# A change to a kernel

A Trainium2 kernel in Tile. Each change is traced through the code before it is run; then its result is given, and at the end why.

## The inputs

From the reference program:

~~~python
D_MODEL = 1024
BATCH = 1
SEQ = 256
DEPTH = 1
DEC_BATCH = 8
DEC_SEQ = 4
PAST_LEN = 2048
PAGE_SIZE = 128
N_META = 16
D_FF = 2816
CONV_A_WIDTH = 3
D_CONV_A = D_MODEL
SSM_EXPAND = 2
D_SSM = SSM_EXPAND * D_MODEL
SSM_HEAD_DIM = 64
SSM_HEADS = D_SSM // SSM_HEAD_DIM
SSM_GROUPS = 4
HEADS_PER_GROUP = SSM_HEADS // SSM_GROUPS
SSM_STATE = 128
SSM_CONV_WIDTH = 4
SSM_CHUNK = 128
D_XBC = D_SSM + 2 * SSM_GROUPS * SSM_STATE
PROJ_SPLITS = (D_CONV_A, D_CONV_A, D_CONV_A, D_SSM, D_XBC, SSM_HEADS, D_MODEL, D_MODEL)
D_IN_PROJ = 3 * D_CONV_A + D_SSM + D_XBC + SSM_HEADS + 2 * D_MODEL
EPS = 1e-6
kernel_name = "hybrid_shortconv_ssd_macaron_step"
_first_inputs = setup_inputs
_narrow_inputs = setup_inputs
~~~

## The kernel

This version passes the check below. Parts that the changes do not touch are left out, as marked.

~~~python
from contextlib import ExitStack
import numpy as np
import concourse.bass as bass
import concourse.tile as tile
from concourse import mybir
from concourse._compat import with_exitstack
F32 = mybir.dt.float32
F32R = mybir.dt.float32r
AF = mybir.ActivationFunctionType
ALU = mybir.AluOpType
P = 128
D = 1024
DC = D // P
FF = 2816
FC = FF // P
NM = 16
NP = 256
NB = 8
NT = 4
S0 = NM + NP
T = S0 + NB * NT
TM = T - NM
H = 32
HD = 64
G = 4
XC = 16
XBC = XC + 2 * G
EPS = 1e-6
UT = 8
V_N1, V_NM, V_N2, V_NF = 0, 8, 16, 24
V_CW = 32
V_CB = V_CW + 4 * XBC
V_AW = V_CB + XBC
V_DS = V_AW + 3 * DC
V_SN = V_DS + XC
# ... lines 36 to 38 left out
C_ID, C_TRI, C_GT, C_ONE, C_GTM, C_ONEM, C_GTS, C_TRIS, C_BM, C_MC = (
    0, 128, 256, 384, 512, 640, 768, 896, 928, 936)
NCONST = 938
def program():
# ... lines 43 to 59 left out
    run([("x", order[0]), ("x", order[1])], DC)
    for m in order[2:]:
        run([("x", m)], DC)
    run([("dt", 0)], DC)
    for m in range(XC):
        run([("x", m)], DC)
    for m in range(DC):
        for ph in ("ac", "ah", "ab"):
            run([(ph, m)], DC)
    for m in range(DC):
        run([("ga", m)], DC)
        run([("ya", m)], DC)
    for m in range(DC):
        run([("z", 2 * m)], DC)
        run([("z", 2 * m + 1)], DC)
        run([("gb", m)], DC)
    run([("yb", 0), ("yb", 1)], XC)
    for m in range(2, DC):
        run([("yb", m)], XC)
    run([("wo", 0), ("wo", 1)], DC)
    for m in range(2, DC):
        run([("wo", m)], DC)
# ... lines 82 to 84 left out
TILES = [e for e in PROGRAM if e[0] == "mm"]
NU = (len(TILES) + UT - 1) // UT
@with_exitstack
def tile_step(ctx: ExitStack, tc: tile.TileContext, wst: bass.AP, xT: bass.AP, vec: bass.AP,
              con: bass.AP, hist: bass.AP, hista: bass.AP, h0t: bass.AP, h0n: bass.AP,
              o_y: bass.AP, o_ca: bass.AP, o_cs: bass.AP, o_hp: bass.AP, o_hs: bass.AP):
    nc = tc.nc
    ctx.enter_context(tc.manual_schedule())
    te, act, dve, pool = nc.tensor, nc.scalar, nc.vector, nc.gpsimd
# ... lines 94 to 100 stand in the diff
        return st, st.enter_context(tc.tile_pool(name=name, bufs=1, side=side, reuse_waits="tile"))
    h_st, hp = opened("right", "hp1")
    h = hp.tile([P, DC, T], F32, name="h")
# ... lines 104 to 115 stand in the diff
        return V[:, c:c + 1]
# ... lines 117 to 127 stand in the diff
        while state["split"] < min(NU, upto):
            u = state["split"]
            w_dma(u + 1)
# ... lines 131 to 138 stand in the diff
    side = []
    clock = {"t": 0, "i": 0}
    def after(n, fn):
        due.append((clock["t"] + n, fn))
    def run_due(force=False):
        while True:
            ready = [d for d in due if force or d[0] <= clock["t"]]
            if not ready:
                return
            d = min(ready, key=lambda q: q[0])
            due.remove(d)
            d[1]()
    def side_step():
        while side:
            gen = side.pop(0)
            try:
                next(gen)
                side.append(gen)
# ... lines 157 to 167 left out
    def drive(ph_stop=None, m_stop=None):
        i = clock["i"]
        while i < len(PROGRAM):
# ... lines 171 to 173 left out
            if e[0] == "mm":
                _, ph, m, k, first, last = e
                t = clock["t"]
                u, s = divmod(t, UT)
                if s == 0:
                    w_dma(u + LD)
                    w_split(u + LS)
                c0, c1 = spans[ph]
                if first:
                    ps_t[ph, m] = psm.tile([P, 512], F32, name=f"ps_{ph}{m}", tag="m")
                o = ps_t[ph, m][:, :c1 - c0]
# ... lines 185 to 187 left out
                te.matmul(o, lhsT=wh, rhs=xh, start=first, stop=False)
                te.matmul(o, lhsT=wh, rhs=xl, start=False, stop=False)
                te.matmul(o, lhsT=wl, rhs=xh, start=False, stop=last)
                clock["t"] = t + 1
                run_due()
                if wanted["every"] and clock["t"] % wanted["every"] == 0:
                    side_step()
            else:
                _, ph, m = e
                c0, c1 = spans[ph]
# ... lines 198 to 217 stand in the diff
                                 op0=ALU.mult, op1=ALU.subtract)
    class Norm:
        def __init__(self, name, v0, c0, pl, split=True):
            self.name, self.v, self.c0, self.n, self.pl = name, v0, c0, T - c0, pl
            self.split = split
            self.r = rr[:, :self.n]
            self.acc = pl.tile([P, self.n], F32, name=name + "_acc", tag="nacc")
            if split:
                self.raw = [pl.tile([P, DC, self.n], F32R, name=name + q, tag="nraw" + q) for q in "hl"]
        def chunk(self, k):
# ... lines 228 to 250 stand in the diff
            return [q[:, k, c0:] for q in un]
    def ffn(i, norm, fp, hook):
        c0, n, nraw = norm.c0, norm.n, 2
        spans.update({"g" + i: (c0, T), "u" + i: (c0, T), "d" + i: (c0, T)})
        hh = fp.tile([P, FC, n], F32R, name="hh" + i)
        hl = fp.tile([P, FC, n], F32R, name="hl" + i)
        sg = {}
        def ev_g(j, ps):
            s = fp.tile([P, n], F32, name=f"sg{i}_{j}", tag="sg", bufs=2)
            if j < nraw:
                q = fp.tile([P, n], F32, name=f"sgr{i}_{j}", tag="hid", bufs=2)
                dve.tensor_tensor(out=q, in0=ps, in1=norm.r, op=ALU.mult)
                act.activation(s, q, AF.Silu)
            else:
                act.activation(s, ps, AF.Silu)
            sg[j] = s
        def ev_u(j, ps):
            s = sg.pop(j)
            q = fp.tile([P, n], F32, name=f"hid{i}_{j}", tag="hid", bufs=2)
            dve.tensor_tensor(out=q, in0=ps, in1=s, op=ALU.mult)
            if j < nraw:
                dve.tensor_tensor(out=q, in0=q, in1=norm.r, op=ALU.mult)
            act.activation(hh[:, j, :], q, AF.Copy)
            dve.tensor_tensor(out=hl[:, j, :], in0=q, in1=hh[:, j, :].bitcast(F32), op=ALU.subtract)
        def ev_d(m, ps):
            dve.scalar_tensor_tensor(out=h[:, m, c0:], in0=ps, scalar=0.5, in1=h[:, m, c0:],
                                     op0=ALU.mult, op1=ALU.add)
            hook(m)
# ... lines 279 to 292 stand in the diff
    drive("x")
    f_st.close()
    mix_st, mp = opened("left", "mix")
# ... lines 296 to 302 stand in the diff
    ocs = xp.tile([P, XBC, NB + 1, 3], F32, name="ocs")
    oca = mp.tile([P, DC, NB + 1, 2], F32, name="oca")
    pool.dma_start(hs_t, hist)
    pool.dma_start(ha_t, hista)
    for t in cb:
        pool.memset(t[:, 0:3], 0.0)
    ya = [mp.tile([P, DC, TM], F32R, name="ya" + q) for q in "hl"]
    yas = mp.tile([P, DC, TM], F32, name="yas")
    nraw = 4
    xorder = [e[2] for e in PROGRAM if e[0] == "ev" and e[1] == "x"]
    xpos = {m: i for i, m in enumerate(xorder)}
    CW = 3 + S0 + NB * 7
    CN = CW - 3
    AW = 2 + NP + NB * 6
    AN = AW - 2
    def blocks(t, a, w):
        return t[:, a:a + NB * w].rearrange("p (b w) -> p b w", w=w)
    def tails(t, a, w, keep):
# ... lines 321 to 327 stand in the diff
            dve.tensor_tensor(out=sb[:, :, 3:7], in0=blocks(ps, S0, NT), in1=blocks(nmx.r, S0, NT),
                              op=ALU.mult)
        else:
            act.activation(b[:, 3:3 + S0], ps[:, 0:S0], AF.Copy)
# ... lines 332 to 346 stand in the diff
        act.activation(t, ps, AF.Copy)
        acs[m] = t
    def ev_ah(m, ps):
        b = ab[m % 2]
        t = acs.pop(m)
        sb = blocks(b, 2 + NP, 6)
        pool.tensor_copy(sb[:, :, 0:2], ha_t[:, m])
        dve.tensor_tensor(out=b[:, 0:2 + NP], in0=ps[:, 0:2 + NP], in1=t[:, 0:2 + NP], op=ALU.mult)
        dve.tensor_tensor(out=sb[:, :, 2:6], in0=blocks(ps, 2 + NP, NT), in1=blocks(t, 2 + NP, NT), op=ALU.mult)
        pool.tensor_copy(oca[:, m], tails(b, NP, 6, 2))
        c = mp.tile([P, AW], F32, name=f"cva{m}", tag="cv", bufs=2)
        w = [vcol(V_AW + 3 * m + q) for q in range(3)]
        dve.tensor_scalar(out=c[:, :AN], in0=b[:, 0:AN], scalar1=w[0], scalar2=None, op0=ALU.mult)
        for q in range(1, 3):
            dve.scalar_tensor_tensor(out=c[:, :AN], in0=b[:, q:q + AN], scalar=w[q], in1=c[:, :AN],
                                     op0=ALU.mult, op1=ALU.add)
        acs[m] = c
    def ev_ab(m, ps):
        c = acs.pop(m)
        t = mp.tile([P, TM], F32, name=f"yat{m}", tag="act", bufs=2)
        dve.tensor_tensor(out=t[:, 0:NP], in0=ps[:, 0:NP], in1=c[:, 0:NP], op=ALU.mult)
        dve.tensor_tensor(out=blocks(t, NP, NT), in0=blocks(ps, NP, NT),
                          in1=blocks(c, 2 + NP, 6)[:, :, 0:NT], op=ALU.mult)
        act.activation(ya[0][:, m, :], t, AF.Copy)
        dve.tensor_tensor(out=ya[1][:, m, :], in0=t, in1=ya[0][:, m, :].bitcast(F32), op=ALU.subtract)
    gt = {}
    def ev_gate(pl, key):
        def ev(m, ps):
            t = pl.tile([P, TM], F32, name=f"{key}{m}", tag="act" if key == "ga" else "gb", bufs=2 if key == "ga" else DC)
            act.activation(t, ps, AF.Tanh, scale=0.5)
            gt[key, m] = t
        return ev
    def ev_ya(m, ps):
        dve.scalar_tensor_tensor(out=yas[:, m, :], in0=gt.pop(("ga", m)), scalar=1.0, in1=ps,
                                 op0=ALU.add, op1=ALU.mult)
    dt_box = {}
    handlers.update({"x": ev_x, "ac": ev_ac, "ah": ev_ah, "ab": ev_ab, "ga": ev_gate(mp, "ga"), "ya": ev_ya})
    handlers["dt"] = lambda m, ps: dt_box["fn"](ps)
    spans.update({"x": (0, T), "dt": (0, T), "ac": (NM - 2, T), "ah": (NM - 2, T), "ab": (NM, T),
                  "ga": (NM, T), "ya": (NM, T), "z": (NM, T), "gb": (NM, T), "yb": (NM, T), "wo": (NM, T)})
# ... lines 387 to 391 left out
    drive("x", xorder[nraw])
    run_due(True)
    hd = dram.tile([P, DC, T], F32, name="hd")
    pool.dma_start(hd, h)
    raw_st.close()
    h_st.close()
# ... lines 398 to 403 stand in the diff
    side += [ssd.prompt(), ssd.sample()]
    wanted["every"] = 2
    drive("z")
    wanted["every"] = 0
    flush_side()
    pool.dma_start(o_ca, oca)
    ssd_st.close()
    h_st, hp = opened("right", "hp2")
    h = hp.tile([P, DC, T], F32, name="h2")
    pool.dma_start(h, hd)
    yn_st, yp = opened("right", "yn")
# ... lines 415 to 421 stand in the diff
        q = yp.tile([P, TM], F32, name=f"ysq{m}", tag="ysq", bufs=4)
        act.activation(q, y, AF.Square)
        g, j = divmod(m, XC // G)
        if j == 0:
            gsq[g] = q
        elif j < 3:
            pool.tensor_tensor(out=gsq[g], in0=gsq[g], in1=q, op=ALU.add)
# ... lines 429 to 442 stand in the diff
    handlers.update({"z": ev_z, "gb": ev_gate(yp, "gb"), "yb": ev_yb})
    operands["yb"] = lambda m, k: (yn[0][:, k, :], yn[1][:, k, :])
    operands["wo"] = operands["ya"]
    drive("wo")
    run_due(True)
    yn_st.close()
    raw_st, rawp = opened("right", "raw2")
    n2 = Norm("n2", V_N2, NM, rawp)
    def ev_wo(m, ps):
        dve.tensor_tensor(out=h[:, m, NM:], in0=ps, in1=h[:, m, NM:], op=ALU.add)
        n2.chunk(m)
    handlers["wo"] = ev_wo
    drive("g2")
    n2.begin(6)
    mix_st.close()
    f_st, fp = opened("left", "f2")
# ... lines 459 to 465 stand in the diff
                                 op0=ALU.mult, op1=ALU.mult)
        nc.sync.dma_start(o_y[:, m, :], o)
    f_st.close()
    raw_st.close()
    h_st.close()
class Scan:
    def __init__(self, tc, pss, dram, xs, V, K, h0t, h0n, o_hp, o_hs):
        self.nc, self.pss, self.dram = tc.nc, pss, dram
        self.xs, self.V, self.K = xs, V, K
        self.h0t, self.h0n, self.o_hp, self.o_hs = h0t, h0n, o_hp, o_hs
        self.n = 0
    def ps(self, tag="s", bufs=None):
        self.n += 1
        return self.pss.tile([P, 512], F32, name=f"sps{self.n}", tag=tag, bufs=bufs)
    def t(self, name, shape, bufs=1, dt=F32, tag=None):
        self.n += 1
        return self.sp.tile(shape, dt, name=f"{name}_{self.n}", tag=tag or name, bufs=bufs)
    def steps(self, psd, xp, mp):
        nc, V, K = self.nc, self.V, self.K
        te, act, dve, pool = nc.tensor, nc.scalar, nc.vector, nc.gpsimd
        x, e, s, q = (xp.tile([P, T], F32, name="dt" + i) for i in "xesq")
        st = mp.tile([P, T], F32, name="dtst")
        an = mp.tile([P, 1], F32, name="an")
        dve.tensor_scalar(out=x, in0=psd, scalar1=V[:, V_DTB:V_DTB + 1], scalar2=None, op0=ALU.add)
        dve.scalar_tensor_tensor(out=e, in0=x, scalar=-1.0, in1=x, op0=ALU.mult, op1=ALU.min)
        act.activation(e, e, AF.Exp)
        act.activation(an, V[:, V_AL:V_AL + 1], AF.Exp)
        dve.tensor_scalar(out=s, in0=e, scalar1=2.0, scalar2=None, op0=ALU.add)
        dve.reciprocal(q, s)
# ... lines 495 to 497 left out
        for c in (13, 11, 9, 7, 5, 3):
            dve.scalar_tensor_tensor(out=q, in0=q, scalar=1.0 / c, in1=e, op0=ALU.add, op1=ALU.mult)
# ... lines 500 to 505 left out
    def setup(self):
        nc, K = self.nc, self.K
        te, act, dve, pool = nc.tensor, nc.scalar, nc.vector, nc.gpsimd
        st = self.st
        ident = K[:, C_ID:C_ID + P]
# ... lines 511 to 514 left out
        for i in range(4):
            src = st[:, i * P - (P - NM) * (i > 0):][:, :P] if i < 3 else rep
            te.transpose(p[:, i * P:(i + 1) * P], src, ident)
        self.dt = dt = self.t("dtt", [P, 4, H])
        self.da = da = self.t("dta", [P, 4, H])
        pv = p.rearrange("p (i c) -> p i c", i=4)
        dve.tensor_copy(dt, pv[:, :, 0:H])
        act.activation(da, pv[:, :, 64:64 + H], AF.Copy)
        yield
        p = self.ps()
        pv = p[:, 0:7 * H].rearrange("p (i c) -> p i c", c=H)
        te.matmul(pv[:, 0], lhsT=K[:, C_GTM:C_GTM + P], rhs=da[:, 0], start=True, stop=True)
        te.matmul(pv[:, 1], lhsT=K[:, C_GT:C_GT + P], rhs=da[:, 1], start=True, stop=True)
        te.matmul(pv[:, 2], lhsT=K[:, C_GT:C_GT + P], rhs=da[:, 2], start=True, stop=True)
        te.matmul(pv[:, 3], lhsT=K[0:32, C_GTS:C_GTS + P], rhs=da[0:32, 3], start=True, stop=True)
        te.matmul(pv[:, 4], lhsT=K[:, C_ONEM:C_ONEM + P], rhs=da[:, 0], start=True, stop=True)
        te.matmul(pv[:, 5], lhsT=K[:, C_ONE:C_ONE + P], rhs=da[:, 1], start=True, stop=True)
        te.matmul(pv[:, 6], lhsT=K[:, C_ONE:C_ONE + P], rhs=da[:, 2], start=True, stop=True)
        er = self.t("er", [P, 7, H])
        act.activation(er, pv, AF.Exp)
        self.etot = er[:, 4:7]
        self.dtr = self.t("dtr", [P, 4, H])
        dve.tensor_tensor(out=self.dtr, in0=dt, in1=er[:, 0:4], op=ALU.mult)
        dve.tensor_scalar(out=self.dtr[:, 0], in0=self.dtr[:, 0], scalar1=K[:, C_MC:C_MC + 1],
                          scalar2=None, op0=ALU.mult)
        yield
        p = self.ps()
        self.cum = self.t("cum", [P, 3, H])
        for i in (1, 2):
            te.matmul(p[:, i * H:(i + 1) * H], lhsT=K[:, C_TRI:C_TRI + P], rhs=da[:, i], start=True, stop=True)
        te.matmul(p[0:32, 3 * H:4 * H], lhsT=K[0:32, C_TRIS:C_TRIS + 32], rhs=da[0:32, 3], start=True, stop=True)
        for i in (1, 2):
            te.matmul(p[0:32, P * i:P * (i + 1)], lhsT=da[:, i], rhs=K[:, C_TRI:C_TRI + P], start=True, stop=True)
        te.matmul(p[0:32, 3 * P:3 * P + 32], lhsT=da[0:32, 3], rhs=K[0:32, C_TRIS:C_TRIS + 32],
                  start=True, stop=True)
        dve.tensor_copy(self.cum[:, 0:2], p[:, H:3 * H].rearrange("p (i c) -> p i c", c=H))
        dve.tensor_copy(self.cum[0:32, 2], p[0:32, 3 * H:4 * H])
        ct = self.t("cumt", [32, 2 * P + 32])
        act.activation(ct, p[0:32, P:3 * P + 32], AF.Copy)
        self.cd = self.dram.tile([H, 2 * P], F32, name="cumd")
        self.cds = self.dram.tile([H, 32], F32, name="cumds")
        pool.dma_start(self.cd, ct[:, 0:2 * P])
        pool.dma_start(self.cds, ct[:, 2 * P:])
        yield
    def prompt(self):
        nc, K, V, xs = self.nc, self.K, self.V, self.xs
        te, act, dve, pool = nc.tensor, nc.scalar, nc.vector, nc.gpsimd
# ... lines 562 to 598 stand in the diff
                    te.transpose(p[:, (2 * (i - 1) + j) * P:(2 * (i - 1) + j + 1) * P],
                                 xs[:, 2 * hg + j, seg0[i]:seg0[i] + P], ident)
            pv = p.rearrange("p (c h d) -> p c h d", c=2, h=4)
            dve.tensor_tensor(out=xd, in0=pv, op=ALU.mult,
                              in1=self.dt[:, 1:3, hs].unsqueeze(3).to_broadcast([P, 2, 4, HD]))
            dve.tensor_tensor(out=xr[:, 1:3], in0=pv, op=ALU.mult,
                              in1=self.dtr[:, 1:3, hs].unsqueeze(3).to_broadcast([P, 2, 4, HD]))
            yield
            p = self.ps()
            for j in range(2):
                te.transpose(p[:, j * P:(j + 1) * P], xs[:, 2 * hg + j, 0:P], ident)
# ... lines 610 to 628 stand in the diff
                o = p[:, i * 2 * P:(i + 1) * 2 * P] if i < 2 else p2[:, 0:2 * P]
                te.matmul(o, lhsT=bt[:, i], rhs=xr[:, i].rearrange("p h d -> p (h d)"), start=True, stop=True)
            act.activation(hm, p[:, 0:2 * P].rearrange("p (h d) -> p h d", h=4), AF.Copy)
            prev = hm
            for i, o in ((1, h1), (2, hf)):
                src = p[:, 2 * P:] if i == 1 else p2[:, 0:2 * P]
                dve.tensor_tensor(out=o, in0=prev, op=ALU.mult,
                                  in1=self.etot[:, i, hs].unsqueeze(2).to_broadcast([P, 4, HD]))
# ... lines 637 to 662 stand in the diff
            dve.tensor_tensor(out=t1, in0=py.rearrange("p (j t) -> p j t", j=2), in1=t1, op=ALU.add)
            for j in range(2):
                y = xs[:, 2 * hg + j, NM:S0]
                m = V_DS + 2 * hg + j
# ... lines 667 to 672 stand in the diff
        te, act, dve, pool = nc.tensor, nc.scalar, nc.vector, nc.gpsimd
        ident = K[:, C_ID:C_ID + P]
        NS = NB * NT
        while not self.ready:
            yield
        hts, hns = {}, {}
        def load(c):
            if c < XC:
                hts[c] = self.t("h0t", [P, NB, P], bufs=2)
                pool.dma_start(hts[c], self.h0t[c])
                hns[c] = self.t("h0n", [P, NB, P], bufs=2)
                pool.dma_start(hns[c], self.h0n[c])
        acb = self.t("acbs", [NS, H, NS], tag="h0o", bufs=2)
        pool.dma_start(acb, self.cds.partition_broadcast(NS))
        p = self.ps()
        for g in range(G):
            te.matmul(p[0:NS, g * NS:(g + 1) * NS], lhsT=xs[:, XC + g, S0:T], rhs=xs[:, XC + G + g, S0:T],
                      start=True, stop=True)
        cbs = self.t("cbs", [NS, G, NS])
        tri = K[0:NS, C_TRIS:C_TRIS + NS].unsqueeze(1).to_broadcast([NS, G, NS])
        dve.tensor_tensor(out=cbs, in0=p[0:NS, 0:G * NS].rearrange("p (g t) -> p g t", g=G), in1=tri, op=ALU.mult)
        yield
        load(0)
        dve.tensor_tensor(out=acb, in0=acb, in1=self.cum[0:NS, 2].unsqueeze(2).to_broadcast([NS, H, NS]),
                          op=ALU.subtract)
        dve.tensor_scalar(out=acb, in0=acb, scalar1=0.0, scalar2=None, op0=ALU.min)
        act.activation(acb, acb, AF.Exp)
        yield
        for g in range(G):
            a = acb[:, 8 * g:8 * g + 8]
            dve.tensor_tensor(out=a, in0=a, in1=cbs[:, g].unsqueeze(1).to_broadcast([NS, 8, NS]), op=ALU.mult)
        load(1)
        yield
        def four(c0):
            r = self.t("rep", [P, 4, 4, NS], bufs=2, tag="tmp")
            src = xs[:, c0:c0 + 4, S0:T].unsqueeze(2).to_broadcast([P, 4, 4, NS])
# ... lines 709 to 711 left out
        rep = four(XC)
        for g in range(G):
            te.transpose(p[:, g * P:(g + 1) * P], rep[:, g], ident)
        bs = self.t("bs", [P, G, P], dt=F32R)
        pv = p.rearrange("p (g n) -> p g n", g=G)
        act.activation(bs, pv, AF.Copy)
        for a in (32, 96):
# ... lines 719 to 725 stand in the diff
            rep = four(4 * g)
            for j in range(4):
                te.transpose(p[:, j * P:(j + 1) * P], rep[:, j], ident)
            pv = p.rearrange("p (h d) -> p h d", h=8)
            hs = slice(8 * g, 8 * g + 8)
            xt = self.t("xdts", [NS, 8, HD], tag="xdts")
            dve.tensor_tensor(out=xt, in0=pv[0:NS], op=ALU.mult,
                              in1=self.dt[0:NS, 3, hs].unsqueeze(2).to_broadcast([NS, 8, HD]))
            xr = self.t("xrs", [P, 8, HD], bufs=2, tag="tmp")
            dve.tensor_tensor(out=xr, in0=pv, op=ALU.mult,
                              in1=self.dtr[:, 3, hs].unsqueeze(2).to_broadcast([P, 8, HD]))
            xf = xr.rearrange("p h d -> p (h d)")
# ... lines 738 to 750 stand in the diff
            dve.tensor_copy(lt, self.da[0:NS, 3, 8 * g:8 * g + 8].unsqueeze(2).to_broadcast([NS, 8, HD]))
            for j in range(4):
                c = 4 * g + j
                te.matmul(p[:, c * NS:(c + 1) * NS], lhsT=lt[:, 2 * j:2 * j + 2].rearrange("p h d -> p (h d)"),
                          rhs=K[0:NS, C_TRIS:C_TRIS + NS], start=True, stop=True)
# ... lines 756 to 762 stand in the diff
                bm = self.t("bm", [P, NB, P], dt=F32R)
                dve.tensor_tensor(out=bm, in0=bs[:, g].bitcast(F32).unsqueeze(1).to_broadcast([P, NB, P]),
# ... lines 765 to 773 stand in the diff
                te.matmul(p, lhsT=xst[:, g, (c % 4) * P:(c % 4 + 1) * P],
                          rhs=bm[:, 4 * q:4 * q + 4].rearrange("p b n -> p (b n)"), start=True, stop=True)
                for i in range(4):
                    b = 4 * q + i
                    dve.scalar_tensor_tensor(out=ho[:, b], in0=hn[:, b],
                                             scalar=ec[:, c, NT * b + NT - 1:NT * b + NT],
                                             in1=p[:, i * P:(i + 1) * P], op0=ALU.mult, op1=ALU.add)
                yield
# ... lines 782 to 792 stand in the diff
    from concourse.bass_utils import run_bass_kernel_spmd
    a = {k: np.asarray(v) for k, v in inputs.items()}
    f = np.float32
    def chan(v, width=1):
        v = v.reshape(width, -1, P)
        return v.transpose(2, 1, 0).reshape(P, -1)
    w_in = a["w_in"][0]
    o = np.cumsum([0, D, D, D, 2048, 3072, H, D, D])
# ... lines 801 to 806 left out
    wst = np.zeros((NU, P, UT, P), f)
    for t, (_, ph, m, k, _, _) in enumerate(TILES):
        wst[t // UT, :, t % UT] = mats[ph][k * P:(k + 1) * P, m * P:(m + 1) * P]
    x = np.concatenate([a["meta_tokens"], a["x_prompt"][0], a["x_sample"].reshape(NB * NT, D)], 0)
    xT = np.ascontiguousarray(x.reshape(T, DC, P).transpose(2, 1, 0))
    vec = np.concatenate([
        chan(a["norm_ffn1"][0]), chan(a["norm_mix"][0]), chan(a["norm_ffn2"][0]), chan(a["norm_final"]),
        chan(a["ssm_conv_w"][0], 4), chan(a["ssm_conv_b"][0]), chan(a["conv_a_w"][0], 3),
        chan(np.repeat(a["d_skip"][0], HD)), chan(a["ssm_norm_w"][0]),
        np.tile(a["dt_bias"][0], 4)[:, None], np.tile(a["a_log"][0], 4)[:, None]], 1)
    i = np.arange(P)
    con = np.zeros((P, NCONST), f)
    con[:, C_ID:C_ID + P] = np.eye(P)
    con[:, C_TRI:C_TRI + P] = i[:, None] <= i[None, :]
    con[:, C_GT:C_GT + P] = i[:, None] > i[None, :]
    con[:, C_ONE:C_ONE + P] = 1
    con[:, C_GTM:C_GTM + P] = (i[:, None] > i[None, :]) & (i[:, None] < NM)
    con[:, C_ONEM:C_ONEM + P] = i[:, None] < NM
    j = i % 32
    same = i[:32, None] // NT == j[None, :] // NT
# ... lines 827 to 848 left out
    hs = r["o_hs"].transpose(2, 0, 1, 3).reshape(NB, H, HD, P)
# ... lines 850 to 852 left out
~~~

## The check

Each version is built for the chip and then run in the instruction-level simulator with its race detector on. The run must end, and the outputs must be finite and agree with the reference within bounds. A version can fail by a data race, a semaphore race, a deadlock, NaN or inf, wrong values, a read of memory that it has not written, or a refusal by the build. The simulator fills memory that was never written with NaN and refuses most reads of bytes that still belong to an earlier tile. Tile gives a tile its slot at its first write; tiles of one tag take their slots in the order in which the code first writes them, while other ready work may be reordered; a deadlock over slots is found when the kernel is built.

## Change 1, to the kernel above

~~~diff
--- before.py
+++ after.py
@@ -94,7 +94,7 @@
     wp = ctx.enter_context(tc.tile_pool(name="wp", bufs=3, reuse_waits="tile"))
     pp = ctx.enter_context(tc.tile_pool(name="pp", bufs=1, reuse_waits="tile"))
     psm = ctx.enter_context(tc.tile_pool(name="psm", bufs=4, space=bass.MemoryType.PSUM, reuse_waits="tile"))
-    pss = ctx.enter_context(tc.tile_pool(name="pss", bufs=3, space=bass.MemoryType.PSUM, reuse_waits="tile"))
+    pss = ctx.enter_context(tc.tile_pool(name="pss", bufs=4, space=bass.MemoryType.PSUM, reuse_waits="tile"))
     dram = ctx.enter_context(tc.tile_pool(name="dram", bufs=1, space=bass.MemoryType.DRAM))
     def opened(side, name):
         st = ExitStack()
@@ -104,12 +104,10 @@
     V = pp.tile([P, NV], F32, name="V")
     K = pp.tile([P, NCONST], F32, name="K")
     rr = pp.tile([P, T], F32, name="rr")
+    tiny = pp.tile([P, 1], F32, name="tiny")
     un = [pp.tile([P, DC, T], F32R, name=n) for n in ("unh", "unl")]
-    act.dma_start(h[:, 0, :], xT[:, 0, :])
-    act.dma_start(V, vec)
-    for k in range(1, DC):
-        act.dma_start(h[:, k, :], xT[:, k, :])
-    act.dma_start(K, con)
+    nc.sync.dma_start(V, vec)
+    nc.sync.dma_start(h[:, 0, :], xT[:, 0, :])
     ident = K[:, C_ID:C_ID + P]
     ones = K[:, C_ONE:C_ONE + P]
     def vcol(c):
@@ -117,11 +115,14 @@
     RAWB, SPLB, LD, LS = 4, 3, 4, 3
     raw_t, hi_t, lo_t = {}, {}, {}
     state = {"dma": 0, "split": 0}
+    def cuts(u):
+        return ((0, 2 * P), (2 * P, UT * P)) if u == 0 else ((0, UT * P),)
     def w_dma(upto):
         while state["dma"] < min(NU, upto):
             u = state["dma"]
             r = wp.tile([P, UT * P], F32, name=f"wraw{u}", tag="wraw", bufs=RAWB)
-            nc.sync.dma_start(r, wst[u])
+            for a, b in cuts(u):
+                nc.sync.dma_start(r[:, a:b], wst[u][:, a:b])
             raw_t[u] = r
             state["dma"] = u + 1
     def w_split(upto):
@@ -131,8 +132,9 @@
             hi = wp.tile([P, UT * P], F32R, name=f"whi{u}", tag="whi", bufs=SPLB)
             lo = wp.tile([P, UT * P], F32R, name=f"wlo{u}", tag="wlo", bufs=SPLB)
             r = raw_t.pop(u)
-            act.activation(hi, r, AF.Copy)
-            dve.tensor_tensor(out=lo, in0=r, in1=hi.bitcast(F32), op=ALU.subtract)
+            for a, b in cuts(u):
+                act.activation(hi[:, a:b], r[:, a:b], AF.Copy)
+                dve.tensor_tensor(out=lo[:, a:b], in0=r[:, a:b], in1=hi[:, a:b].bitcast(F32), op=ALU.subtract)
             hi_t[u], lo_t[u] = hi, lo
             state["split"] = u + 1
     due = []
@@ -198,20 +200,55 @@
                 handlers[ph](m, ps_t.pop((ph, m))[:, :c1 - c0])
             i += 1
         clock["i"] = i
-    def r_from_squares(name, sqs, count, r, pl):
+    def preload(func):
+        act.activation(tiny, V[:, 0:1], func)
+    def rms_scale(name, sqs, count, r, pl, delay, then=None):
         n = r.shape[-1]
+        starts = (0, P, n - P)
         ps = pss.tile([P, 512], F32, name=name + "_ss", tag="s")
-        for i, s in enumerate(sqs):
-            te.matmul(ps[:, :n], lhsT=ones, rhs=s, start=i == 0, stop=i == len(sqs) - 1)
-        ms = pl.tile([P, n], F32, name=name + "_ms", tag="nms")
-        sr = pl.tile([P, n], F32, name=name + "_sr", tag="nsr")
-        dve.tensor_scalar(out=ms, in0=ps[:, :n], scalar1=1.0 / count, scalar2=EPS,
-                          op0=ALU.mult, op1=ALU.add)
+        for i, a in enumerate(starts):
+            for j, q in enumerate(sqs):
+                te.matmul(ps[:, i:i + 1], lhsT=q[:, a:a + P], rhs=ones[:, 0:1], start=j == 0,
+                          stop=j == len(sqs) - 1)
+        ms, sr, rt = (pl.tile([P, 3], F32, name=f"{name}_{q}", tag="n" + q, bufs=2) for q in ("ms", "sr", "rt"))
+        dg = pl.tile([P, 3, P], F32, name=name + "_dg", tag="ndg")
+        dve.tensor_scalar(out=ms, in0=ps[:, 0:3], scalar1=1.0 / count, scalar2=EPS, op0=ALU.mult, op1=ALU.add)
         act.activation(sr, ms, AF.Sqrt)
-        dve.reciprocal(r, sr)
-        dve.tensor_tensor(out=sr, in0=r, in1=r, op=ALU.mult)
+        preload(AF.Silu)
+        dve.reciprocal(rt, sr)
+        dve.tensor_tensor(out=sr, in0=rt, in1=rt, op=ALU.mult)
         dve.scalar_tensor_tensor(out=sr, in0=sr, scalar=-0.5, in1=ms, op0=ALU.mult, op1=ALU.mult)
-        dve.scalar_tensor_tensor(out=r, in0=sr, scalar=1.5, in1=r, op0=ALU.add, op1=ALU.mult)
+        dve.scalar_tensor_tensor(out=rt, in0=sr, scalar=1.5, in1=rt, op0=ALU.add, op1=ALU.mult)
+        for i in range(3):
+            dve.tensor_scalar(out=dg[:, i], in0=ident, scalar1=rt[:, i:i + 1], scalar2=None, op0=ALU.mult)
+        def spread():
+            pr = pss.tile([P, 512], F32, name=name + "_r", tag="s")
+            for i, a in enumerate(starts):
+                b = max(a, i * P)
+                te.matmul(pr[:, b:a + P], lhsT=ones, rhs=dg[:, i, b - a:], start=True, stop=True)
+            act.activation(r, pr[:, :n], AF.Copy)
+            if then:
+                then()
+        if delay:
+            after(delay, spread)
+        else:
+            spread()
+    def scaled_splits(name, pl, tag, chunks, x, r, hi, lo, w):
+        prev = []
+        def low():
+            for k, t in prev:
+                dve.scalar_tensor_tensor(out=lo(k), in0=t, scalar=w(k), in1=hi(k).bitcast(F32),
+                                         op0=ALU.mult, op1=ALU.subtract)
+            prev.clear()
+        def one(k):
+            t = pl.tile([P, r.shape[-1]], F32, name=f"{name}_t{k}", tag=tag, bufs=3)
+            dve.tensor_tensor(out=t, in0=x(k), in1=r, op=ALU.mult)
+            act.activation(hi(k), t, AF.Copy, scale=w(k))
+            low()
+            prev.append((k, t))
+        for i, k in enumerate(chunks):
+            after(1 + i, lambda k=k: one(k))
+        after(1 + len(chunks), low)
     def split_scaled(hi, lo, x, w):
         act.activation(hi, x, AF.Copy, scale=w)
         dve.scalar_tensor_tensor(out=lo, in0=x, scalar=w, in1=hi.bitcast(F32),
@@ -228,23 +265,20 @@
             hk = h[:, k, self.c0:]
             if self.split:
                 split_scaled(self.raw[0][:, k, :], self.raw[1][:, k, :], hk, vcol(self.v + k))
-            if k == 0:
-                act.activation(self.acc, hk, AF.Square)
-                return
-            self.sq = self.pl.tile([P, self.n], F32, name=f"{self.name}_sq{k}", tag="nsq", bufs=2)
-            act.activation(self.sq, hk, AF.Square)
-            if k < DC - 1:
+            if k == DC - 2:
+                preload(AF.Sqrt)
+            self.sq = self.pl.tile([P, self.n], F32, name=f"{self.name}_sq{k}", tag="nsq", bufs=3)
+            act.activation(self.acc if k == 0 else self.sq, hk, AF.Square)
+            if 0 < k < DC - 1:
                 dve.tensor_tensor(out=self.acc, in0=self.acc, in1=self.sq, op=ALU.add)
-        def finish(self):
-            r_from_squares(self.name, [self.acc, self.sq], D, self.r, self.pl)
+        def finish(self, delay, then=None):
+            rms_scale(self.name, [self.acc, self.sq], D, self.r, self.pl, delay, then)
         def begin(self, delay):
-            def go():
-                self.finish()
-                for k in range(DC):
-                    t = self.pl.tile([P, self.n], F32, name=f"{self.name}_t{k}", tag="nsq", bufs=2)
-                    dve.tensor_tensor(out=t, in0=h[:, k, self.c0:], in1=self.r, op=ALU.mult)
-                    split_scaled(un[0][:, k, self.c0:], un[1][:, k, self.c0:], t, vcol(self.v + k))
-            after(delay, go)
+            def splits():
+                scaled_splits(self.name, self.pl, "nsq", range(DC), lambda k: h[:, k, self.c0:], self.r,
+                              lambda k: un[0][:, k, self.c0:], lambda k: un[1][:, k, self.c0:],
+                              lambda k: vcol(self.v + k))
+            after(delay, lambda: self.finish(8, splits))
         def get(self, raw, k, c0):
             if raw:
                 return [q[:, k, c0 - self.c0:] for q in self.raw]
@@ -279,14 +313,19 @@
         operands["g" + i] = operands["u" + i] = lambda m, k: norm.get(m < nraw, k, c0)
         operands["d" + i] = lambda m, k: (hh[:, k, :], hl[:, k, :])
         handlers["g" + i], handlers["u" + i], handlers["d" + i] = ev_g, ev_u, ev_d
+    w_dma(1)
+    nc.sync.dma_start(h[:, 1:4, :], xT[:, 1:4, :])
+    nc.sync.dma_start(h[:, 4:8, :], xT[:, 4:8, :])
     w_dma(2)
+    nc.sync.dma_start(K, con)
     raw_st, rawp = opened("right", "raw1")
     f_st, fp = opened("left", "f1")
     n1 = Norm("n1", V_N1, 0, rawp)
     nmx = Norm("nm", V_NM, 0, rawp)
+    w_split(1)
     for k in range(DC):
-        if k in (0, 3, 6):
-            w_split(k // 3 + 1)
+        if k == 5:
+            w_split(2)
         n1.chunk(k)
     n1.begin(6)
     ffn("1", n1, fp, nmx.chunk)
@@ -296,7 +335,7 @@
     x_st, xp = opened("left", "xphase")
     nmx.begin(6)
     xs = mp.tile([P, XBC, T], F32, name="xs")
-    cb = [xp.tile([P, 3 + S0 + NB * 7 + 4], F32, name=f"cb{i}") for i in range(2)]
+    cb = [xp.tile([P, 3 + S0 + NB * 7 + 4], F32, name=f"cb{i}") for i in range(3)]
     ab = [mp.tile([P, 2 + NP + NB * 6 + 4], F32, name=f"ab{i}") for i in range(2)]
     hs_t = xp.tile([P, XBC, NB, 3], F32, name="hist")
     ha_t = mp.tile([P, DC, NB, 2], F32, name="hista")
@@ -321,7 +360,7 @@
         return t[:, a:a + (NB + 1) * w].rearrange("p (i w) -> p i w", w=w)[:, :, 0:keep]
     def ev_x(m, ps):
         i = xpos[m]
-        b = cb[i % 2]
+        b = cb[i % 3]
         sb = blocks(b, 3 + S0, 7)
         if i < nraw:
             dve.tensor_tensor(out=b[:, 3:3 + S0], in0=ps[:, 0:S0], in1=nmx.r[:, 0:S0], op=ALU.mult)
@@ -332,15 +371,17 @@
             act.activation(sb[:, :, 3:7], blocks(ps, S0, NT), AF.Copy)
         pool.tensor_copy(sb[:, :, 0:3], hs_t[:, m])
         pool.tensor_copy(ocs[:, m], tails(b, S0, 7, 3))
-        c = mp.tile([P, CW], F32, name=f"cv{m}", tag="cv", bufs=2)
+        c = xp.tile([P, CW], F32, name=f"cv{m}", tag="cv", bufs=3)
         w = [vcol(V_CW + 4 * m + q) for q in range(4)]
         dve.tensor_scalar(out=c[:, :CN], in0=b[:, 0:CN], scalar1=w[0], scalar2=None, op0=ALU.mult)
         for q in range(1, 4):
             dve.scalar_tensor_tensor(out=c[:, :CN], in0=b[:, q:q + CN], scalar=w[q], in1=c[:, :CN],
                                      op0=ALU.mult, op1=ALU.add)
-        bias = vcol(V_CB + m)
-        act.activation(xs[:, m, 0:S0], c[:, 0:S0], AF.Silu, bias=bias)
-        act.activation(blocks(xs[:, m, :], S0, NT), blocks(c, 3 + S0, 7)[:, :, 0:NT], AF.Silu, bias=bias)
+        def last():
+            bias = vcol(V_CB + m)
+            act.activation(xs[:, m, 0:S0], c[:, 0:S0], AF.Silu, bias=bias)
+            act.activation(blocks(xs[:, m, :], S0, NT), blocks(c, 3 + S0, 7)[:, :, 0:NT], AF.Silu, bias=bias)
+        after(6, last)
     acs = {}
     def ev_ac(m, ps):
         t = mp.tile([P, TM + 2], F32, name=f"act{m}", tag="act", bufs=2)
@@ -398,6 +439,7 @@
     ssd = Scan(tc, pss, dram, xs, V, K, h0t, h0n, o_hp, o_hs)
     dt_box["fn"] = lambda ps: ssd.steps(ps, xp, mp)
     drive("ac")
+    run_due(True)
     pool.dma_start(o_cs, ocs)
     x_st.close()
     ssd_st, ssd.sp = opened("right", "ssd")
@@ -415,7 +457,7 @@
     yn = [yp.tile([P, XC, TM], F32R, name="yn" + q) for q in "hl"]
     gsq = {}
     def ev_z(m, ps):
-        s = yp.tile([P, TM], F32, name=f"sz{m}", tag="sz", bufs=2)
+        s = yp.tile([P, TM], F32, name=f"sz{m}", tag="sz", bufs=3)
         act.activation(s, ps, AF.Silu)
         y = xs[:, m, NM:]
         dve.tensor_tensor(out=y, in0=y, in1=s, op=ALU.mult)
@@ -429,14 +471,15 @@
         else:
             def fin():
                 r = yp.tile([P, TM], F32, name=f"gr{g}", tag="gr", bufs=2)
-                r_from_squares(f"g{g}", [gsq[g], q], HD * H // G, r, yp)
-                for mm in range(4 * g, 4 * g + 4):
-                    t = yp.tile([P, TM], F32, name=f"ynt{mm}", tag="sz", bufs=2)
-                    dve.tensor_tensor(out=t, in0=xs[:, mm, NM:], in1=r, op=ALU.mult)
-                    split_scaled(yn[0][:, mm, :], yn[1][:, mm, :], t, vcol(V_SN + mm))
+                def splits():
+                    scaled_splits(f"g{g}", yp, "sz", range(4 * g, 4 * g + 4), lambda k: xs[:, k, NM:], r,
+                                  lambda k: yn[0][:, k, :], lambda k: yn[1][:, k, :],
+                                  lambda k: vcol(V_SN + k))
+                preload(AF.Sqrt)
+                rms_scale(f"g{g}", [gsq[g], q], HD * H // G, r, yp, 8, splits)
             after(6, fin)
     def ev_yb(m, ps):
-        t = yp.tile([P, TM], F32, name=f"mg{m}", tag="sz", bufs=2)
+        t = yp.tile([P, TM], F32, name=f"mg{m}", tag="sz", bufs=3)
         dve.scalar_tensor_tensor(out=t, in0=gt.pop(("gb", m)), scalar=1.0, in1=ps, op0=ALU.add, op1=ALU.mult)
         dve.tensor_tensor(out=t, in0=t, in1=yas[:, m, :], op=ALU.add)
         split_scaled(ya[0][:, m, :], ya[1][:, m, :], t, 0.5)
@@ -459,7 +502,8 @@
     nf = Norm("nf", V_NF, NM, fp, split=False)
     ffn("2", n2, fp, nf.chunk)
     drive()
-    nf.finish()
+    run_due(True)
+    nf.finish(0)
     for m in range(DC):
         o = fp.tile([P, TM], F32, name=f"o{m}", tag="o", bufs=4)
         dve.scalar_tensor_tensor(out=o, in0=h[:, m, NM:], scalar=vcol(V_NF + m), in1=nf.r,
@@ -562,37 +606,34 @@
         ident = K[:, C_ID:C_ID + P]
         yield from self.setup()
         self.ready = True
+        NH = 8
         seg0 = (0, NM, NM + P)
+        box = {}
         def load(hg):
-            a = self.t("acb", [P, 4, 2 * P], bufs=2)
-            pool.dma_start(a, self.cd[4 * hg:4 * hg + 4, :].partition_broadcast(P))
-            return a
-        nxt = load(0)
-        for hg in range(8):
-            g = hg // 2
-            acb = nxt
-            if hg + 1 < 8:
-                nxt = load(hg + 1)
-            if hg % 2 == 0:
-                p = self.ps()
-                for c in range(2):
-                    a = seg0[c + 1]
-                    te.matmul(p[:, c * P:(c + 1) * P], lhsT=xs[:, XC + g, a:a + P],
-                              rhs=xs[:, XC + G + g, a:a + P], start=True, stop=True)
-                cbm = self.t("cbm", [P, 2, P])
-                tri = K[:, C_TRI:C_TRI + P].unsqueeze(1).to_broadcast([P, 2, P])
-                dve.tensor_tensor(out=cbm, in0=p[:, 0:2 * P].rearrange("p (c t) -> p c t", c=2), in1=tri,
-                                  op=ALU.mult)
-                yield
-                p = self.ps()
-                for i in range(3):
-                    te.transpose(p[:, i * P:(i + 1) * P], xs[:, XC + g, seg0[i]:seg0[i] + P], ident)
-                bt = self.t("bt", [P, 3, P])
-                act.activation(bt, p[:, 0:3 * P].rearrange("p (i n) -> p i n", i=3), AF.Copy)
-                yield
+            if hg < NH:
+                box["acb"] = self.t("acb", [P, 4, 2 * P])
+                pool.dma_start(box["acb"], self.cd[4 * hg:4 * hg + 4, :].partition_broadcast(P))
+        def group(g):
+            p = self.ps()
+            for c in range(2):
+                a = seg0[c + 1]
+                te.matmul(p[:, c * P:(c + 1) * P], lhsT=xs[:, XC + g, a:a + P],
+                          rhs=xs[:, XC + G + g, a:a + P], start=True, stop=True)
+            cbm = box["cbm"] = self.t("cbm", [P, 2, P])
+            tri = K[:, C_TRI:C_TRI + P].unsqueeze(1).to_broadcast([P, 2, P])
+            dve.tensor_tensor(out=cbm, in0=p[:, 0:2 * P].rearrange("p (c t) -> p c t", c=2), in1=tri,
+                              op=ALU.mult)
+            yield
+            p = self.ps()
+            for i in range(3):
+                te.transpose(p[:, i * P:(i + 1) * P], xs[:, XC + g, seg0[i]:seg0[i] + P], ident)
+            bt = box["bt"] = self.t("bt", [P, 3, P])
+            act.activation(bt, p[:, 0:3 * P].rearrange("p (i n) -> p i n", i=3), AF.Copy)
+            yield
+        def tokens(hg):
             hs = slice(4 * hg, 4 * hg + 4)
-            xd = self.t("xd", [P, 2, 4, HD])
-            xr = self.t("xr", [P, 3, 4, HD])
+            xd = box["xd", hg] = self.t("xd", [P, 2, 4, HD], bufs=2)
+            xr = box["xr", hg] = self.t("xr", [P, 3, 4, HD])
             p = self.ps()
             for i in (1, 2):
                 for j in range(2):
@@ -610,19 +651,29 @@
             dve.tensor_tensor(out=xr[:, 0], in0=p[:, 0:2 * P].rearrange("p (h d) -> p h d", h=4), op=ALU.mult,
                               in1=self.dtr[:, 0, hs].unsqueeze(2).to_broadcast([P, 4, HD]))
             yield
-            w = self.t("w", [P, 4, 2, P])
+        def weights(hg):
+            acb = box["acb"]
+            w = box["w", hg] = self.t("w", [P, 4, 2, P])
             for j in range(4):
                 for c in range(2):
-                    dve.tensor_scalar(out=w[:, j, c], in0=acb[:, j, c * P:(c + 1) * P],
-                                      scalar1=self.cum[:, c, 4 * hg + j:4 * hg + j + 1], scalar2=0.0,
-                                      op0=ALU.subtract, op1=ALU.min)
+                    act.activation(w[:, j, c], acb[:, j, c * P:(c + 1) * P], AF.Relu, scale=-1.0,
+                                   bias=self.cum[:, c, 4 * hg + j:4 * hg + j + 1])
                 if j % 2:
-                    act.activation(w[:, j - 1:j + 1], w[:, j - 1:j + 1], AF.Exp)
+                    act.activation(w[:, j - 1:j + 1], w[:, j - 1:j + 1], AF.Exp, scale=-1.0)
                     yield
-            dve.tensor_tensor(out=w, in0=w, in1=cbm.unsqueeze(1).to_broadcast([P, 4, 2, P]), op=ALU.mult)
-            hm = self.t("hm", [P, 4, HD])
-            h1 = self.t("h1", [P, 4, HD])
-            hf = self.t("hf", [P, 4, HD])
+            eb = box["eb", hg] = self.t("eb", [P, 2, 2, P])
+            for half in range(2):
+                a = slice(64 * half, 64 * half + 64)
+                act.activation(eb[a].rearrange("p j c t -> p j (c t)"),
+                               acb[a].rearrange("p (j k) t -> p j k t", k=2)[:, :, half], AF.Exp)
+            dve.tensor_tensor(out=w, in0=w, in1=box["cbm"].unsqueeze(1).to_broadcast([P, 4, 2, P]), op=ALU.mult)
+            load(hg + 1)
+            yield
+        def states(hg):
+            hs = slice(4 * hg, 4 * hg + 4)
+            xr, bt = box.pop(("xr", hg)), box["bt"]
+            hm, h1, hf = (self.t(q, [P, 4, HD]) for q in ("hm", "h1", "hf"))
+            box["h", hg] = hm, h1
             p = self.ps()
             p2 = self.ps()
             for i in range(3):
@@ -637,26 +688,23 @@
                 dve.tensor_tensor(out=o, in0=src.rearrange("p (h d) -> p h d", h=4), in1=o, op=ALU.add)
                 prev = o
             pool.dma_start(self.o_hp[hg], hf.rearrange("p h d -> p (h d)"))
-            eb = self.t("eb", [P, 2, 2, P])
-            for half in range(2):
-                a = slice(64 * half, 64 * half + 64)
-                act.activation(eb[a].rearrange("p j c t -> p j (c t)"),
-                               acb[a].rearrange("p (j k) t -> p j k t", k=2)[:, :, half], AF.Exp)
-            yield
+            yield
+        def outputs(hg):
+            g = hg // 2
+            xd, w, eb, (hm, h1) = (box.pop((q, hg)) for q in ("xd", "w", "eb", "h"))
             py = self.ps()
             po = self.ps()
-            for j in range(2):
-                for c in range(2):
-                    for k in range(2):
-                        te.matmul(py[64 * k:64 * k + 64, (2 * j + c) * P:(2 * j + c + 1) * P],
-                                  lhsT=xd[:, c, 2 * j + k], rhs=w[:, 2 * j + k, c], start=True, stop=True)
             for j in range(2):
                 for c in range(2):
                     src = hm if c == 0 else h1
                     te.matmul(po[:, (2 * j + c) * P:(2 * j + c + 1) * P],
                               lhsT=src[:, 2 * j:2 * j + 2].rearrange("p h d -> p (h d)"),
                               rhs=xs[:, XC + G + g, seg0[c + 1]:seg0[c + 1] + P], start=True, stop=True)
-            yield
+            for j in range(2):
+                for c in range(2):
+                    for k in range(2):
+                        te.matmul(py[64 * k:64 * k + 64, (2 * j + c) * P:(2 * j + c + 1) * P],
+                                  lhsT=xd[:, c, 2 * j + k], rhs=w[:, 2 * j + k, c], start=True, stop=True)
             t1 = self.t("t1", [P, 2, 2 * P], bufs=2, tag="tmp")
             dve.tensor_tensor(out=t1, in0=po.rearrange("p (j t) -> p j t", j=2),
                               in1=eb.rearrange("p j c t -> p j (c t)"), op=ALU.mult)
@@ -667,6 +715,19 @@
                 dve.scalar_tensor_tensor(out=y, in0=y, scalar=V[:, m:m + 1], in1=t1[:, j], op0=ALU.mult,
                                          op1=ALU.add)
             yield
+        load(0)
+        yield from group(0)
+        yield from tokens(0)
+        yield from weights(0)
+        for hg in range(NH):
+            yield from states(hg)
+            if hg + 1 < NH:
+                yield from tokens(hg + 1)
+                if hg % 2:
+                    yield from group((hg + 1) // 2)
+            yield from outputs(hg)
+            if hg + 1 < NH:
+                yield from weights(hg + 1)
     ready = False
     def sample(self):
         nc, K, V, xs = self.nc, self.K, self.V, self.xs
@@ -719,7 +780,6 @@
             dve.tensor_tensor(out=bs[a:a + 32], in0=pv[a:a + 32], in1=bs[a:a + 32].bitcast(F32), op=ALU.subtract)
         yield
         xst = self.t("xst", [P, G, 512], dt=F32R)
-        pd = self.ps()
         ydt = self.t("ydt", [P, XC, NS])
         for g in range(G):
             p = self.ps()
@@ -738,13 +798,14 @@
             act.activation(xst[:, g], xf, AF.Copy)
             dve.tensor_tensor(out=xst[64:P, g], in0=xf[64:P], in1=xst[64:P, g].bitcast(F32), op=ALU.subtract)
             yield
+            pd = self.ps()
             for j in range(8):
                 hh = 8 * g + j
-                c, k = divmod(hh, 2)
+                c, k = divmod(j, 2)
                 te.matmul(pd[64 * k:64 * k + 64, c * NS:(c + 1) * NS], lhsT=xt[:, j], rhs=acb[:, hh],
                           start=True, stop=True)
-            yield
-        act.activation(ydt, pd.rearrange("p (c t) -> p c t", c=XC), AF.Copy)
+            act.activation(ydt[:, 4 * g:4 * g + 4], pd[:, 0:4 * NS].rearrange("p (c t) -> p c t", c=4), AF.Copy)
+            yield
         p = self.ps()
         for g in range(G):
             lt = self.t("dar", [NS, 8, HD], tag="xdts")
@@ -756,7 +817,7 @@
         ec = self.t("ec", [P, XC, NS])
         act.activation(ec, p.rearrange("p (c t) -> p c t", c=XC), AF.Exp)
         yield
-        yo = self.ps(tag="yo", bufs=1)
+        yo = self.t("yo", [P, XC, NS])
         for c in range(XC):
             g = c // 4
             if c % 4 == 0:
@@ -765,9 +826,11 @@
                                   in1=K[:, C_BM:C_BM + NB].unsqueeze(2).to_broadcast([P, NB, P]), op=ALU.mult)
             ht, hn = hts.pop(c), hns.pop(c)
             ho = self.t("h0o", [P, NB, P], bufs=2)
+            p = self.ps()
             for b in range(NB):
-                te.matmul(yo[:, c * NS + NT * b:c * NS + NT * b + NT], lhsT=ht[:, b],
+                te.matmul(p[:, NT * b:NT * b + NT], lhsT=ht[:, b],
                           rhs=xs[:, XC + G + g, S0 + NT * b:S0 + NT * b + NT], start=True, stop=True)
+            dve.tensor_tensor(out=yo[:, c], in0=p[:, 0:NS], in1=ec[:, c], op=ALU.mult)
             yield
             for q in range(2):
                 p = self.ps()
@@ -782,11 +845,10 @@
             pool.dma_start(self.o_hs[c], ho)
             load(c + 2)
         y = xs[:, 0:XC, S0:T]
-        dve.tensor_tensor(out=ec, in0=yo.rearrange("p (c t) -> p c t", c=XC), in1=ec, op=ALU.mult)
-        dve.tensor_tensor(out=ec, in0=ec, in1=ydt, op=ALU.add)
+        dve.tensor_tensor(out=yo, in0=yo, in1=ydt, op=ALU.add)
         yield
         dve.tensor_tensor(out=y, in0=y, in1=V[:, V_DS:V_DS + XC].unsqueeze(2).to_broadcast([P, XC, NS]), op=ALU.mult)
-        dve.tensor_tensor(out=y, in0=y, in1=ec, op=ALU.add)
+        dve.tensor_tensor(out=y, in0=y, in1=yo, op=ALU.add)
         yield
 def kernel(**inputs):
     import concourse.bacc as bacc
~~~

### Trace

**Step 1. The diff, in order.**
- `pss` goes from 3 to 4 bufs; the `yo` PSUM tag disappears later.
- `tiny` is added; the loads of V, h and K move to the sync queue.
- `cuts(0)` splits unit 0's DMA, hi and lo at column 256.
- `r_from_squares` becomes `rms_scale` plus a delayed `spread`; `scaled_splits` is new. Tags nms, nsr, nrt (2 bufs), ndg (1), nsq (3).
- `Norm.chunk`, `finish` and `begin` are rewritten; the early `w_split` calls are rearranged.
- `cb` has 3 entries; `cv` of x moves to `xp` with 3 bufs; the Silu is deferred by 6 ticks. A `run_due(True)` is added after `drive("ac")`.
- `sz` gets 3 bufs; the group norm uses the new functions. `run_due(True)` is added before `nf.finish(0)`.
- `prompt` is split into stages; acb goes to 1 buf, xd to 2. `sample`: pd per group, yo in SBUF.

**Step 2. PSUM.** Before: psm 4 + s 3 + yo 1 = 8 banks. After: 4 + 4 = 8. The prompt stages hold at most two tiles (`p, p2` or `py, po`), and no printed stage keeps one past a yield. The old `pd`, live across all groups, is gone. Four slots suffice even beside a norm tile.

**Step 3. Startup.** V, h chunk 0, wraw0, the other h chunks, wraw1 and K are loaded by tile-tracked DMAs. `w_split(1)` and `w_split(2)` call `w_dma` first; `drive` at t=0 calls `w_dma(4)` and `w_split(3)`, giving unit 2. The cuts cover 0–256 and 256–1024. Is `wst[u]` two-dimensional, so that `[:, a:b]` is legal? The host array starts as (NU, P, UT, P) and the later host lines are left out. The 2-D `r` was already matched to `wst[u]`, and `o_hp[hg]` receives an explicitly flattened `hf`, which suggests matching shapes; a small doubt remains.

**Step 4. Arithmetic of `rms_scale`.** T=304: starts 0, 128, 176. Each matmul has a 128-column stationary slice of the squares and one column of ones, so token a+p lands in partition p of column i. Each column finishes its two-matmul group before the next begins. A start clears bits over the bank but not data, as the Trainium skill's "PSUM — Partial Sum Buffer" states, so columns 0 and 1 survive. `dg[:, i]` is diagonal. Spread writes [0,128), [128,256), and for i=2, b=256, width 48, from `dg[:,2,80:]`, token 176+80=256. For n=288: a=160, offset 96, width 32. All n columns are written before the Copy. The Newton step still gives rt·(1.5 − 0.5·ms·rt²).

**Step 5. Is r written before its readers?** `begin(6)` runs finish at tick 6 and spread at tick 14. For x, the first pair takes 16 ticks, so `ev_x` comes after r. The splits run at ticks 15–22 and the last low part at 23; the fifth x, the first non-raw one, starts at tick 32. For g and u the program lines are left out. With the raw blocks run as pairs or fours the first eviction is at 15 or later; a lone `g0` would evict at 8. Nothing printed shows the lone form, and the first non-raw block lies at 32 for two g plus two u.

**Step 6. Deferred splits.** `one(k)` writes t, writes hi, then finishes the previous lo; at most two t are live in three nsq slots. The last group norm: `ev_z(15)` at t0, finish t0+6, spread t0+14, lows done by t0+19. gb7 takes 8 ticks, then yb0 uses one tick per k: k=12 is needed at t0+20. In `sz`, two t and one s fit three slots. The single `dg` is read at spread, well before the next group's finish. Forced `run_due` loops until nested entries are gone, so closing raw1, yn and xphase leaves nothing pending.

**Step 7. `chunk(0)`** allocates `sq0` but writes `acc`. A tile with no write takes no slot, and nothing reads it. Chunk 7's `sq` survives to finish. `preload(AF.Sqrt)` reads V column 0, a norm weight: a negative one would make a NaN. The weights' sign is not printed.

**Step 8. x phase.** Three `cb` are all memset; `i % 3` is consistent. `cv` is read at +6 ticks; the first two evictions come at 15 and 16, their Silus at 21 and 22, third eviction at 24: two live of three. `run_due(True)` precedes `x_st.close()` and the scan's reads of xs.

**Step 9. Prompt order.** The sequence is states(0), tokens(1), outputs(0), weights(1), states(1), tokens(2), group(1), outputs(1), weights(2).
- xd(0) and xd(1) overlap: 2 bufs. xr(1) is written after states(0) read xr(0).
- w and eb are rewritten after outputs(hg). hm and h1 are rewritten after it too.
- group(1) replaces bt after states(1) and cbm after weights(1); their next users are hg=2, group 1. Correct.
- acb: `load(hg + 1)` is issued after the eb reads, so its slot waits only on earlier work. At hg=7 load(8) does nothing.
- outputs(hg) changes chunks 2hg and 2hg+1 of xs, whose token transposes came earlier.

The weights are exp(−relu(cum − acb)) = exp(min(acb − cum, 0)), the old value; the bias is a [P,1] operand, legal on ScalarE.

**Step 10. Sample.** `c, k = divmod(j, 2)` gives local chunks 0–3; the Copy fills ydt[4g..4g+3], equal to the old hh//2. acb stays in its h0o slot until these matmuls, and ho comes later. yo[:, c] is p·ec with one PSUM input; ec stays intact for the state scalars, and all 16 columns are filled before the add.

**Step 11. Space.** The ssd phase printed sum: pp 25268 + wp 40960 + mix 66388 + ssd 78720 = 211336 bytes, against about 208 KiB usable (the skill's "SBUF — State Buffer"). That is tight, with small unseen tiles. By difference: acb −4096, xd +2048, yo +2048, cv in mix −200, tiny +4. This phase does not grow beyond the version that fitted. x phase: the same pp, wp and mix plus xp 17752, h 9728, raw 25928 = 186024. z phase: right side 67784, under ssd's.

**Step 12. Weighing.** No printed line yields a fault. The riskiest new access is the read of `norm.r` in the first raw evictions, now written at tick 14; for x the 16-tick pair `run([("x", order[0]), ("x", order[1])], DC)` closes it, and for g and u the deciding lines are unseen. Next come the slicing of `wst[u]` and Sqrt of V. The forecast is a pass.

Verdict before the run: it passes the check (chance of passing: 80 in 100).

### Result

The version passed the check.

## Why change 1 passed

A near version produced NaN or inf:

~~~text
NonfiniteError: dt.float32@acb_12_3687_set:[[1024, 128], [1, 128]]_acted has 7410 nonfinite elements, 45.22705078125%
~~~

From that version to this one:

~~~diff
--- before.py
+++ after.py
@@ -594,6 +594,4 @@
         dve.tensor_copy(self.cum[:, 0:2], p[:, H:3 * H].rearrange("p (i c) -> p i c", c=H))
         dve.tensor_copy(self.cum[0:32, 2], p[0:32, 3 * H:4 * H])
-        self.ncum = self.t("ncum", [P, 2, H])
-        dve.tensor_scalar(out=self.ncum, in0=self.cum[:, 0:2], scalar1=-1.0, scalar2=None, op0=ALU.mult)
         ct = self.t("cumt", [32, 2 * P + 32])
         act.activation(ct, p[0:32, P:3 * P + 32], AF.Copy)
@@ -659,7 +657,8 @@
             for j in range(4):
                 for c in range(2):
-                    act.activation(w[:, j, c], acb[:, j, c * P:(c + 1) * P], AF.Exp,
-                                   bias=self.ncum[:, c, 4 * hg + j:4 * hg + j + 1])
+                    act.activation(w[:, j, c], acb[:, j, c * P:(c + 1) * P], AF.Relu, scale=-1.0,
+                                   bias=self.cum[:, c, 4 * hg + j:4 * hg + j + 1])
                 if j % 2:
+                    act.activation(w[:, j - 1:j + 1], w[:, j - 1:j + 1], AF.Exp, scale=-1.0)
                     yield
             eb = box["eb", hg] = self.t("eb", [P, 2, 2, P])
@@ -668,7 +667,5 @@
                 act.activation(eb[a].rearrange("p j c t -> p j (c t)"),
                                acb[a].rearrange("p (j k) t -> p j k t", k=2)[:, :, half], AF.Exp)
-            wv = w.rearrange("p j c t -> p j (c t)")
-            cb = box["cbm"].rearrange("p c t -> p (c t)").unsqueeze(1).to_broadcast([P, 4, 2 * P])
-            dve.scalar_tensor_tensor(out=wv, in0=wv, scalar=1.0, in1=cb, op0=ALU.min, op1=ALU.mult)
+            dve.tensor_tensor(out=w, in0=w, in1=box["cbm"].unsqueeze(1).to_broadcast([P, 4, 2, P]), op=ALU.mult)
             load(hg + 1)
             yield
~~~

The easiest place to break is the decay weight in `weights`. Partition s holds `self.cum`, columns hold `acb` over t. `cum` is a running sum of `da`. If `da` is negative, as its use as a decay suggests (its lines are left out), `acb - cum` is positive wherever t < s. Large values there overflow `Exp`, although `cbm` later multiplies them by zero.

The passing code writes `AF.Relu, scale=-1.0` with `bias=self.cum[...]`, giving max(cum − acb, 0), then `AF.Exp, scale=-1.0`. The exponent is never above zero, so every result is at most 1. The old kernel did it with `op0=ALU.subtract, op1=ALU.min`.

The near version applied `AF.Exp` directly with `bias=self.ncum[...]` and clamped only afterwards, by `scalar=1.0` and `op0=ALU.min`. The message names an activation result of an `acb` view with 128 columns and 7410 nonfinite elements. Those are 45.2% of 128 × 128 = 16384, and fewer than the 8128 strictly masked pairs, which fits overflow on the masked side.

The deciding rule comes from the message: the run stops at a nonfinite activation result. A later min would turn +inf into 1 and the mask into 0, so a wrong final output on a chip is unlikely (not run).

The trace in hindsight. The forecast was right. Step 9 decided it for the near fault: exp(−relu(cum − acb)) = exp(min(acb − cum, 0)) holds the exponent at or below zero. It gave this as an equality with the old value and did not say that a bare `Exp` overflows in the masked half; step 12 ranked other accesses as riskiest.

Step 11's sums recount to 211336, 186024 and 67784 bytes.

Steps 3, 5 and 7 rested partly on left-out or unprinted facts: the shape behind `wst[u]`, the g and u order, the sign of V column 0. The pass shows that none of the three makes a fault for these inputs, in the simulator only; it does not show the g and u order itself.

To carry over. When a masked exponential moves to another engine, check that its argument is clamped before `Exp`, in the masked half too. A min or a zero mask afterwards still leaves a nonfinite intermediate that this check refuses.
